# A change to a kernel

A Trainium2 kernel in Tile. Each change is traced through the code before it is run; then its result is given, and at the end why.

## The inputs

From the reference program:

~~~python
D_MODEL = 1024
BATCH = 1
SEQ = 512
DEPTH = 1
N_MEM = 256
NSA_WIDTH = D_MODEL // 2
HG_WIDTH = D_MODEL - NSA_WIDTH
NSA_HEAD_DIM = 64
NSA_HEADS = NSA_WIDTH // NSA_HEAD_DIM
NSA_KV_GROUPS = 2
NSA_HPG = NSA_HEADS // NSA_KV_GROUPS
CMP_BLOCK = 32
CMP_STRIDE = 16
CMP_HIDDEN = 256
SEL_BLOCK = 64
SEL_TOP_N = 16
WINDOW = 512
Q_BLOCK = 128
FORCE_BONUS = 1.0e4
HG_KEY_DIM = 128
HG_VAL_DIM = 128
HG_HEADS = HG_WIDTH // HG_VAL_DIM
HG_CHUNK = 64
XA_HEADS = 4
XA_HEAD_DIM = D_MODEL // XA_HEADS
MOE_GROUPS = 4
MOE_EXPERTS_PER_GROUP = 8
MOE_N_EXPERTS = MOE_GROUPS * MOE_EXPERTS_PER_GROUP
MOE_TOP_K = 2
MOE_D_FF = 512
MOE_BLOCK = 128
DEEPNORM_ALPHA = (2.0 * DEPTH) ** 0.25
DEEPNORM_BETA = (8.0 * DEPTH) ** -0.25
LN_EPS = 1e-5
RMS_EPS = 1e-6
NEG_INF = -1e30
NSA_Q_COLS = NSA_HEADS * NSA_HEAD_DIM
NSA_KV_COLS = NSA_KV_GROUPS * NSA_HEAD_DIM
NSA_GATE_COLS = NSA_HEADS * 3
HG_QF_COLS = HG_HEADS * HG_KEY_DIM
HG_IV_COLS = HG_HEADS * HG_VAL_DIM
~~~

The reference program's inputs, by name, type and shape:

~~~text
x: float32 [1, 512, 1024]
mem: float32 [1, 256, 1024]
w_in: float32 [1, 1024, 3352]
cmp_pe_k: float32 [1, 32, 64]
cmp_pe_v: float32 [1, 32, 64]
cmp_w1_k: float32 [1, 2048, 256]
cmp_w2_k: float32 [1, 256, 64]
cmp_w1_v: float32 [1, 2048, 256]
cmp_w2_v: float32 [1, 256, 64]
nsa_norm_g: float32 [1, 512]
hg_lb_logits: float32 [2, 512]
hg_norm_g: float32 [1, 128]
w_out: float32 [1, 1024, 1024]
ln1_g: float32 [1, 1024]
ln1_b: float32 [1, 1024]
xa_wq: float32 [1, 1024, 1024]
xa_wk: float32 [1, 1024, 1024]
xa_wv: float32 [1, 1024, 1024]
xa_wo: float32 [1, 1024, 1024]
ln2_g: float32 [1, 1024]
ln2_b: float32 [1, 1024]
moe_w_group: float32 [1, 1024, 4]
moe_b_group: float32 [1, 4]
moe_w_expert: float32 [1, 1024, 32]
moe_b_expert: float32 [1, 32]
moe_w_gate: float32 [1, 32, 1024, 512]
moe_w_up: float32 [1, 32, 1024, 512]
moe_w_down: float32 [1, 32, 512, 1024]
ln3_g: float32 [1, 1024]
ln3_b: float32 [1, 1024]
~~~

## The kernel

This version passes the check below. Parts that the changes do not touch are left out, as marked.

~~~python
from contextlib import ExitStack
from itertools import zip_longest
import numpy as np
import concourse.bacc as bacc
import concourse.bass as bass
import concourse.tile as tile
from concourse import mybir
from concourse.bass_utils import run_bass_kernel_spmd
F32 = mybir.dt.float32
F32R = mybir.dt.float32r
BF16 = mybir.dt.bfloat16
I32 = mybir.dt.int32
U8 = mybir.dt.uint8
AF = mybir.ActivationFunctionType
OP = mybir.AluOpType
AX = mybir.AxisListType
P = 128
S = 512
D = 1024
NT = S // P
KD = D // P
NEG = -1e30
ALPHA = 2.0 ** 0.25
LN_EPS = 1e-5
RMS_EPS = 1e-6
NE = 32
SLOTS = 2 * S
# ... lines 28 to 30 left out
NOWHERE = 65536.0
FITS = "a block starts below the number of token-expert pairs, 1024"
def body(ctx, tc, A, out):
    nc = tc.nc
    V, SC, PO, PE, SP = nc.vector, nc.scalar, nc.gpsimd, nc.tensor, nc.sync
    const = ctx.enter_context(tc.tile_pool(name="const", bufs=1))
    lnp = ctx.enter_context(tc.tile_pool(name="lnp", bufs=4))
    psum = ctx.enter_context(tc.tile_pool(name="psum", bufs=1, space=bass.MemoryType.PSUM))
    cA = ctx.enter_context(ExitStack())
    cna = cA.enter_context(tc.tile_pool(name="cna", bufs=1))
    soft = cA.enter_context(tc.tile_pool(name="soft", bufs=2))
    strm = cA.enter_context(tc.tile_pool(name="strm", bufs=3))
    one = cA.enter_context(tc.tile_pool(name="one", bufs=1))
# ... lines 44 to 46 left out
    def slot(tag, name, shape, dt=F32):
# ... lines 48 to 51 left out
    def bank(name, tag=None):
        if tag is None:
            tag = ("ps", "pj", "ps", "ph", "ps", "pj", "ps", "ph")[turn[0] % 8]
            turn[0] += 1
        return psum.tile([P, 512], F32, name=name, tag=tag, bufs=BANKS[tag])
    def f(ap):
        return ap.bitcast(F32)
    def mm(o, l, r, start, stop):
        PE.matmul(o, l, r, start=start, stop=stop, skip_group_check=True)
# ... lines 61 to 64 left out
    def parts(hi, lo, src, scale=None):
# ... lines 66 to 76 left out
    PO.iota(jmp, pattern=[[1, P]], base=0, channel_multiplier=-1, allow_small_or_imprecise_dtypes=True)
    ident = const.tile([P, P], F32, name="ident")
    V.tensor_scalar(ident, jmp, 0.0, None, op0=OP.is_equal)
    identb = cna.tile([P, P], BF16, name="identb")
    V.tensor_scalar(identb, jmp, 0.0, None, op0=OP.is_equal)
    maskb = cna.tile([P, P], BF16, name="maskb")
    V.tensor_scalar(maskb, jmp, 0.0, NEG, op0=OP.is_gt, op1=OP.mult)
    before = const.tile([P, P], BF16, name="before")
    V.tensor_scalar(before, jmp, 0.0, None, op0=OP.is_gt)
    ones = cna.tile([P, P], F32, name="ones")
    PO.memset(ones, 1.0)
    epsr = const.tile([P, 2], F32, name="epsr")
# ... lines 89 to 132 left out
        for _ in proj_parts(ws, rhs, outs):
# ... lines 134 to 143 left out
    def halves_of_banks(name, n, tag=None):
        bs = [bank(name, tag) for _ in range(n // 2)]
# ... lines 146 to 184 left out
    ps = bank("pssm")
# ... lines 186 to 222 left out
    w1 = []
    for jq, tg in enumerate(("r0", "r1", "r2", "x1")):
        w1.append(slot(tg, f"w1{jq}", [2, 4, 256]))
        for s, nm in enumerate(("k", "v")):
# ... lines 227 to 231 left out
    bs, os_ = halves_of_banks("psv", NT)
# ... lines 233 to 239 left out
    ps = bank("psg2")
# ... lines 241 to 244 left out
    SC.activation(G, G, AF.Exp, scale=-1.0)
    V.tensor_scalar(G, G, 1.0, None, op0=OP.add)
# ... lines 247 to 259 left out
    w2 = []
    for s, nm in enumerate(("k", "v")):
# ... lines 262 to 274 left out
    V.tensor_scalar(hu, hu, 0.044715, 1.0, op0=OP.mult, op1=OP.add)
    V.tensor_tensor(hu, hu, hid, OP.mult)
    V.tensor_scalar(hu, hu, -20.0, None, op0=OP.max)
    SC.activation(hu, hu, AF.Exp, scale=-2.0 * float(np.sqrt(2.0 / np.pi)))
    V.tensor_scalar(hu, hu, 1.0, None, op0=OP.add)
    V.reciprocal(hu, hu)
    V.tensor_tensor(hid, hid, hu, OP.mult)
    ps = bank("pshT", "ph")
    for c in range(2):
        PE.transpose(ps[:, c * P:(c + 1) * P], hid[:, c * P:(c + 1) * P], ident)
    hT = spare[:, 256:512].rearrange("p (c t) -> p c t", t=P)
# ... lines 286 to 289 left out
    ps = bank("pskc", "ph")
# ... lines 291 to 294 left out
    for hh in range(8):
# ... lines 296 to 301 left out
        ps = bank("psvc", "ph")
# ... lines 303 to 308 left out
    PO.iota(cval, pattern=[[P, NT], [-16, 32]], base=-31, channel_multiplier=1, allow_small_or_imprecise_dtypes=True)
    V.tensor_scalar(cval, cval, 0.0, None, op0=OP.is_ge)
# ... lines 311 to 315 left out
        ps = bank("psct", "ph")
# ... lines 317 to 320 left out
    for i in range(NT):
        ps = bank("psc2", "ph")
# ... lines 323 to 325 left out
        st = soft.tile([P, 3, 8], F32, name="sct")
# ... lines 327 to 337 left out
        ps = bank("psc3", "ph")
# ... lines 339 to 344 left out
    def nsa_pair(hp, fill=None):
# ... lines 346 to 348 left out
        for b in range(2):
            for r in range(2):
                h = 2 * hp + r
                Pt = soft.tile([P, 1280], F32, name="Pt")
                st = soft.tile([P, 3, 4], F32, name="st")
                for i in range(NT):
# ... lines 355 to 362 left out
                    SC.activation(Pt[:, offp[i]:offp[i] + n], ps[:, 0:n], AF.Exp, bias=st[:, 0, i:i + 1],
                                  accum_out=st[:, 1, i:i + 1])
# ... lines 365 to 368 left out
                for i in range(NT):
                    n = (i + 1) * P
                    V.tensor_scalar(Pt[:, offp[i]:offp[i] + n], Pt[:, offp[i]:offp[i] + n], st[:, 2, i:i + 1], None,
                                    op0=OP.mult)
                PT = soft.tile([P, 1280], F32, name="PT", bufs=3)
                for js in ((0,), (1, 3), (2,)):
                    ps = bank("pspt", "ps")
                    c = 0
                    for j in js:
                        for i in range(j, NT):
                            t = PE.transpose(ps[:, c:c + P], Pt[:, offp[i] + j * P:offp[i] + (j + 1) * P], ident)
                            if fill and i == 0:
                                tc.keep_in_program_order(t)
                            c += P
                    o0 = offt[js[0]]
                    (V.tensor_copy if js[0] == 1 else SC.copy)(PT[:, o0:o0 + c], ps[:, 0:c])
                PTs[r] = PT
                yield
            for j in range(NT):
                for r in range(2):
                    n = (NT - j) * P
                    mm(oT[r * 64:(r + 1) * 64, j * P:S], VN[:, j, b * P + g * 64:b * P + g * 64 + 64],
                       PTs[r][:, offt[j]:offt[j] + n], b == 0 and j == 0, False)
        mm(oT, VC[:, g, hp % 2, :], PcT[:, g, :], False, True)
        SC.copy(ON[:, hp, :], oT)
    Q0 = slot("x0", "Q0", [4, S])
    F_ = slot("r0", "F", [4, S])
    K_ = slot("r1", "K", [4, S])
    def hgrn_f():
        for c in range(2):
            pf = [bank("psf", "pj") for _ in range(2)]
            proj_T(ws, x_rhs, pf)
            hs = slice(2 * c, 2 * c + 2)
            for n in range(2):
                V.tensor_scalar(K_[:, 2 * c + n, :], pf[n], -43.0, None, op0=OP.max)
            SC.activation(K_[:, hs], K_[:, hs], AF.Exp, scale=-1.0)
            SC.activation(K_[:, hs], K_[:, hs], AF.Ln, bias=1.0)
            SC.activation(K_[:, hs], K_[:, hs], AF.Exp, scale=-1.0)
            for n in range(2):
# ... lines 408 to 410 left out
                V.tensor_scalar(K_[:, h], K_[:, h], lb[:, 1, h:h + 1], -1.0, op0=OP.subtract, op1=OP.mult)
    def hgrn_q():
        for c in range(2):
            pf = [bank("psq", "pj") for _ in range(2)]
            proj_T(ws, x_rhs, pf)
            for n in range(2):
                SC.copy(Q0[:, 2 * c + n], pf[n])
    HI = slot("r4", "HI", [NT, 512])
    def hgrn_i():
        for c in range(2):
            bs, os_ = halves_of_banks("psi", NT, "pj")
            proj_N(ws, x_lhs, os_)
            for n in range(2):
                SC.copy(HI[:, 2 * n:2 * n + 2, c * 256:(c + 1) * 256], bs[n].rearrange("p (i c) -> p i c", c=256))
    KL = K_
    OH = Q0
    def hgrn_head(h):
        ATT = cna.tile([P, 1280], F32, name="ATT", bufs=2)
        AD = ATT[:, 0:S].rearrange("p (a t) -> p a t", t=P)
        PO.memset(AD, 0.0)
        def level_out(n, lhs, rhs):
            ps = bank("psl", "ph")
            for a in range(4):
                ts = slice(a * P, (a + 1) * P)
                mm(ps[:, ts], lhs[:, ts], rhs[:, ts], a == 0, a == 3)
            V.copy_predicated(AD, lm[:, n, :].unsqueeze(1).to_broadcast([P, 4, P]),
# ... lines 437 to 440 left out
        for n in range(7):
# ... lines 442 to 447 left out
            V.tensor_tensor(q2[:, :, m:2 * m], q2[:, :, m:2 * m], c2[:, :, 0:1].to_broadcast([P, nb, m]), OP.mult)
            PO.tensor_tensor(k2[:, :, 0:m], k2[:, :, 0:m], c2[:, :, 1:2].to_broadcast([P, nb, m]), OP.mult)
# ... lines 450 to 452 left out
            yield
        QK = soft.tile([P, 3, P], F32, name="QK", tag="Pt")
        Qx, Kx = QK[:, 0:2], QK[:, 2]
        SC.copy(Qx[:, 0, :], qu[:, 2 * P:3 * P])
# ... lines 457 to 459 left out
        ps = bank("psx", "ph")
        mm(ps[:, 0:P], kl[:, 0:P], qu[:, P:2 * P], True, False)
        mm(ps[:, P:3 * P], Kx, qx, False, False)
        mm(ps[:, 3 * P:4 * P], kl[:, 2 * P:3 * P], qu[:, 3 * P:4 * P], False, True)
        ps2 = bank("psx2", "ph")
        mm(ps2[:, 0:2 * P], kl[:, P:2 * P], qx, True, True)
        SC.copy(ATT[:, 4 * P:8 * P], ps)
        SC.copy(ATT[:, 8 * P:10 * P], ps2[:, 0:2 * P])
        po = bank("pso", "ph")
        for j in range(NT):
            hi = HI[:, j, h * P:(h + 1) * P]
            mm(po[:, j * P:(j + 1) * P], hi, AD[:, j, :], j == 0, False)
            if j < 3:
                c = (4 * P, 8 * P, 7 * P)[j]
                mm(po[:, (j + 1) * P:S], hi, ATT[:, c:c + (3 - j) * P], False, j == 2)
        SC.copy(OH[:, h, :], po)
    QU = slot("r2", "QU", [4, S])
    def nsa(hp):
        for _ in nsa_pair(hp):
            pass
    def hgrn(*heads):
        for _ in zip_longest(*[hgrn_head(h) for h in heads]):
            pass
# ... lines 483 to 490 left out
    HG = slot("q0", "HG", [4, S])
    SG = slot("t3", "SG", [4, S])
    def gates():
        for c in range(2):
            pf = [bank("psgt", "pj") for _ in range(2)]
            yield from proj_parts(ws, x_rhs, pf)
# ... lines 497 to 499 left out
    for _ in range(EARLY):
        next(fill)
    hgrn(2, 3)
    def rms(rr, pr, n):
        SC.activation(rr, pr, AF.Ln, scale=1.0 / n, bias=epsr[:, 0:1])
        SC.activation(rr, rr, AF.Exp, scale=-0.5)
    SQ = slot("r1", "SQ", [4, S])
    RR = slot("r4", "RR", [4, S])
    for h in range(4):
        PO.tensor_tensor(SQ[:, h], OH[:, h], OH[:, h], OP.mult)
        pr = bank("psr2", "ph")
        mm(pr, ones, SQ[:, h], True, True)
        rms(RR[:, h], pr, 128)
        V.scalar_tensor_tensor(OH[:, h, :], OH[:, h, :], hgg, RR[:, h], op0=OP.mult, op1=OP.mult)
    HH, HL, NH = (slot(f"t{r}", f"mix{r}", [4, S], F32R) for r in range(3))
    NL = slot("q1", "NL", [4, S], F32R)
    def wcols(nm):
        return [[A[nm][0][:, c * 256:(c + 1) * 256]] for c in range(4)]
    def gated():
        for h in range(0, 4, 2):
            hs = slice(h, h + 2)
            V.tensor_scalar(SG[:, hs], HG[:, hs], -43.0, None, op0=OP.max)
            SC.activation(SG[:, hs], SG[:, hs], AF.Exp, scale=-1.0)
            SC.activation(SG[:, hs], SG[:, hs], AF.Ln, bias=1.0)
            SC.activation(SG[:, hs], SG[:, hs], AF.Exp, scale=-1.0)
            V.tensor_tensor(SG[:, hs], SG[:, hs], HG[:, hs], OP.mult)
            V.tensor_tensor(OH[:, hs], OH[:, hs], SG[:, hs], OP.mult)
            SC.copy(HH[:, hs], OH[:, hs])
            V.tensor_tensor(HL[:, hs], OH[:, hs], f(HH[:, hs]), OP.subtract)
    wo_ = stream(wcols("w_out"), halves=[(0, 1), (1, 1), (0, 0), (1, 0), (2, 1), (2, 0), (3, 1), (3, 0)])
    om = {}
    def out_half(c, hi, lo, first, ends=None):
        w = next(wo_)
        if first:
            om[c] = halves_of_banks("psm", NT, ("pj", "ph", None, None)[c])[1]
        for i, o in enumerate(om[c]):
            ts = slice(i * P, (i + 1) * P)
            for k in range(4):
                mm3(o, hi[:, k, ts], lo[:, k, ts], w[:, 0, k, :], w[:, 1, k, :], first and k == 0 and i % 2 == 0,
                    not first and k == 3)
            if ends:
                ends(i)
            yield
    def fills():
        n = 0
        for _ in fill:
            n += 1
            yield
        gated()
        for _ in ws:
            pass
        for c in range(2):
            yield from out_half(c, HH, HL, True)
    fl = fills()
    def steps():
        for n in FILLS:
            for _ in range(n):
                next(fl)
            yield
    for _ in nsa_pair(3, steps()):
        pass
    for _ in fl:
        pass
    pr = bank("psr", "ps")
    for c in range(4):
        sq = soft.tile([P, S], F32, name="sq", tag="PT", bufs=3)
        if c < 3:
            PO.tensor_tensor(sq, ON[:, c], ON[:, c], OP.mult)
        else:
            SC.activation(sq, ON[:, c], AF.Square)
        mm(pr, ones, sq, c == 0, c == 3)
    rr = soft.tile([P, S], F32, name="rr", tag="PT", bufs=3)
    rms(rr, pr, 512)
    for c in range(4):
# ... lines 574 to 579 stand in the diff
        return t
    stats = {}
    def statistics(xs, i, c, key, n):
        if (key, i) not in stats:
            stats[key, i] = lnp.tile([P, 4, 6], F32, name="bst")[:, 0:n, :]
        V.bn_stats(stats[key, i][:, c, :], xs)
    def residual(xs, ps, i, c, key):
        V.scalar_tensor_tensor(xs, xs, ALPHA, ps, op0=OP.mult, op1=OP.add)
        statistics(xs, i, c, key, 4)
    def moments(i, key):
        ag = lnp.tile([P, 4], F32, name="bag")
        mean, rs = ag[:, 0:1], ag[:, 2:3]
        V.bn_aggr(ag[:, 0:2], stats[key, i].rearrange("p a b -> p (a b)"))
        V.tensor_scalar(mean, mean, -1.0, None, op0=OP.mult)
        SC.activation(rs, ag[:, 1:2], AF.Ln, bias=epsr[:, 1:2])
        SC.activation(rs, rs, AF.Exp, scale=-0.5)
        return mean, rs, ag[:, 3:4]
    def normalise(xt, mean, rs, shift, gb, spare=False):
        if spare:
            V.tensor_tensor(shift, mean, rs, OP.mult)
            SC.activation(xt, xt, AF.Identity, scale=rs, bias=shift)
            PO.tensor_tensor(xt, xt, gb[:, 0, :], OP.mult)
            PO.tensor_tensor(xt, xt, gb[:, 1, :], OP.add)
        else:
            V.scalar_tensor_tensor(xt, xt, mean, gb[:, 0, :], op0=OP.add, op1=OP.mult)
            V.scalar_tensor_tensor(xt, xt, rs, gb[:, 1, :], op0=OP.mult, op1=OP.add)
    x1 = [slot(f"x{a}", f"x1{a}", [2, D]) for a in range(2)]
    for i in range(NT):
        SP.dma_start(x1[i // 2][:, i % 2, :], A["x"][0, i * P:(i + 1) * P, :])
    gb1 = bcast_rows(slot("r2", "gb1", [2, D]), ("ln1_g", "ln1_b"))
    def tok(x, i):
        return x[i // 2][:, i % 2, :]
    for c, half in ((0, 0), (1, 0), (2, 1), (2, 0), (3, 1), (3, 0)):
        cs = slice(c * 256, (c + 1) * 256)
        for _ in out_half(c, *((HH, HL, True) if half else (NH, NL, False)),
                          None if half else lambda i: residual(tok(x1, i)[:, cs], om[c][i], i, c, 1)):
            pass
    for _ in wo_:
        pass
    for i in range(NT):
        normalise(tok(x1, i), *moments(i, 1), gb1)
    mn = slot("r3", "mn", [2, D])
    for m in range(2):
        SP.dma_start(mn[:, m, :], A["mem"][0, m * P:(m + 1) * P, :])
    mT = [slot(f"r{4 + r}", f"mT{r}", [KD, 256], F32R) for r in range(2)]
    for m in range(2):
        for a in range(2):
            ps = bank("psmt")
            for k in range(4):
                PE.transpose(ps[:, k * P:(k + 1) * P], mn[:, m, (4 * a + k) * P:(4 * a + k + 1) * P], ident)
            ks, ts = slice(4 * a, 4 * a + 4), slice(m * P, (m + 1) * P)
            parts(mT[0][:, ks, ts], mT[1][:, ks, ts], ps.rearrange("p (k t) -> p k t", t=P))
    XV = [slot(f"r{r}", f"XV{r}", [2, D], F32R) for r in range(2)]
    ws = stream(wcols("xa_wv") + wcols("xa_wk") + wcols("xa_wq"))
    for c in range(4):
        bs, os_ = halves_of_banks("psxv", 2)
        proj_N(ws, lambda r, n, m: mT[r][:, n, m * P:(m + 1) * P], os_)
        cs = slice(c * 256, (c + 1) * 256)
        parts(XV[0][:, :, cs], XV[1][:, :, cs], bs[0].rearrange("p (m c) -> p m c", c=256))
    x1T = [[slot(f"t{2 * r + a}", f"x1T{r}{a}", [4, S], F32R) for a in range(2)] for r in range(2)]
    for i in range(NT):
        for a in range(2):
            ps = bank("pst")
            for k in range(4):
                PE.transpose(ps[:, k * P:(k + 1) * P], tok(x1, i)[:, (4 * a + k) * P:(4 * a + k + 1) * P], ident)
            ts = slice(i * P, (i + 1) * P)
            parts(x1T[0][a][:, :, ts], x1T[1][a][:, :, ts], ps.rearrange("p (k t) -> p k t", t=P))
    XK = [slot(f"k{r}", f"XK{r}", [KD, 256], F32R) for r in range(2)]
    for c in range(4):
        ps = [bank("psxk") for _ in range(2)]
# ... lines 650 to 653 left out
    for h in range(4):
        XQ = slot(f"q{h % 2}", "XQ", [2, 2, S], F32R)
        pq = [bank("psxq", "pj") for _ in range(2)]
# ... lines 657 to 660 left out
        st = soft.tile([P, 3, 4], F32, name="st")
        for i in range(NT):
            ps = bank("psxs", "ps")
            for kk in range(2):
                n = 2 * h + kk
                ts = slice(i * P, (i + 1) * P)
                mm3(ps[:, 0:256], XQ[:, 0, kk, ts], XQ[:, 1, kk, ts], XK[0][:, n, :], XK[1][:, n, :], kk == 0, kk == 1)
            V.tensor_reduce(st[:, 0, i:i + 1], ps[:, 0:256], AX.X, OP.max, negate=True)
            SC.activation(Px[:, i, :], ps[:, 0:256], AF.Exp, bias=st[:, 0, i:i + 1], accum_out=st[:, 1, i:i + 1])
        V.reciprocal(st[:, 2, :], st[:, 1, :])
        V.tensor_tensor(Px, Px, st[:, 2, :].unsqueeze(2).to_broadcast([P, NT, 256]), OP.mult)
        PXT = [soft.tile([P, 1280], F32R, name=f"PXT{r}", tag="PT", bufs=3)[:, 0:1024].rearrange("p (m t) -> p m t", t=S)
               for r in range(2)]
        for m in range(2):
            ps = bank("psxp", "ph")
            for i in range(NT):
                PE.transpose(ps[:, i * P:(i + 1) * P], Px[:, i, m * P:(m + 1) * P], ident)
            parts(PXT[0][:, m, :], PXT[1][:, m, :], ps)
        xo = slot(f"r{2 + h}", "XO", [2, 2, S], F32R)
        for kk in range(2):
            n = 2 * h + kk
            ps = bank("psxo", "ph")
            for m in range(2):
                cs = slice(n * P, (n + 1) * P)
                mm3(ps, XV[0][:, m, cs], XV[1][:, m, cs], PXT[0][:, m, :], PXT[1][:, m, :], m == 0, m == 1)
            parts(xo[:, 0, kk, :], xo[:, 1, kk, :], ps)
        XO.append(xo)
    for _ in ws:
        pass
    cR.close()
    wsrc = [(e, kind, hf) for e in range(NE) for kind in "gud" for hf in range(2)]
    W = {}
    ringA = ctx.enter_context(tc.tile_pool(name="ringA", bufs=1, side="right", reuse_waits="tile"))
    ring = [(ringA, n) for n in range(RING_A)]
    cT = ctx.enter_context(ExitStack())
    rt = cT.enter_context(tc.tile_pool(name="rt", bufs=1, side="right", reuse_waits="tile"))
    cL = ctx.enter_context(ExitStack())
    late = cL.enter_context(tc.tile_pool(name="late", bufs=1, side="right", reuse_waits="tile"))
    sent = [0]
    def next_place(shape, name):
        pool, place = ring[sent[0] % len(ring)]
        sent[0] += 1
        return pool.tile([P] + shape, F32, name=name, tag=f"w{place}")
    def pump(n=6):
        for e, kind, hf in wsrc[sent[0]:sent[0] + n]:
            t = next_place([2, D] if kind == "d" else [4, FF], f"w{kind}")
            if kind == "d":
                src = A["moe_w_down"][0, e, hf * 256:(hf + 1) * 256, :]
            else:
                src = A["moe_w_gate" if kind == "g" else "moe_w_up"][0, e, hf * 512:(hf + 1) * 512, :]
            SP.dma_start(t, src.rearrange("(p k) c -> p k c", p=P))
            W[e, kind, hf] = t
    def more(ctx, name, places):
        assert sent[0] == len(ring)
        pool = ctx.enter_context(tc.tile_pool(name=name, bufs=1, reuse_waits="tile"))
# ... lines 716 to 720 left out
    SP.dma_start(wr[:, :, 0:4], A["moe_w_group"][0].rearrange("(k p) c -> p k c", p=P))
    SP.dma_start(wr[:, :, 4:36], A["moe_w_expert"][0].rearrange("(k p) c -> p k c", p=P))
    SP.dma_start(br[:, 0:4], A["moe_b_group"].to_broadcast([P, 4]))
    SP.dma_start(br[:, 4:36], A["moe_b_expert"].to_broadcast([P, 32]))
    gbt = late.tile([P, 4, P], F32, name="gbt", tag="x2T", bufs=2)[0:16, 0, :]
    for n, nm in enumerate(("ln2_g", "ln2_b")):
        SP.dma_start(gbt[8 * n:8 * n + 8, :], A[nm].rearrange("o (k p) -> (o k) p", p=P))
    ps = bank("psgb", "ph")
    PE.transpose(ps[:, 0:16], gbt, ident[:16, :16])
    gcol, sums = scratch[:, 324:340], scratch[:, 340:412]
    V.tensor_copy(gcol, ps[:, 0:16])
    for n in (1, 0):
        t = wr if n == 0 else scratch[:, 412:700].rearrange("p (k c) -> p k c", c=36)
        V.tensor_tensor(t, wr, gcol[:, 8 * n:8 * n + 8].unsqueeze(2).to_broadcast([P, 8, 36]), OP.mult)
        V.tensor_reduce(sums[:, 36 * (1 - n):36 * (2 - n)], t.rearrange("p k c -> p c k"), AX.X, OP.add)
    ps = bank("pssum", "ph")
    mm(ps[:, 0:72], ones, sums, True, True)
# ... lines 738 to 740 left out
    PO.memset(onesb, 1.0)
    route = Router(nc, rt, scratch[:, 412:])
    gb2 = bcast_rows(slot("r0", "gb2", [2, D]), ("ln2_g", "ln2_b"))
    ws = stream(wcols("xa_wo"), place={7: "r1"})
# ... lines 745 to 747 left out
    for c in range(2):
        bs, os_ = halves_of_banks("psm", NT)
        cs = slice(c * 256, (c + 1) * 256)
        proj_N(ws, o_lhs, os_, lambda i: residual(tok(x2, i)[:, cs], os_[i], i, c, 2))
    w4 = [next(ws) for _ in range(4)]
    for _ in ws:
        pass
    pump(RING_A)
    x2d = ctx.enter_context(tc.tile_pool(name="x2d", bufs=1, space=bass.MemoryType.DRAM)).tile([S, D], F32, name="x2d")
    pslg = bank("pslg", "ph")
    def logits(i, a):
        xt = late.tile([P, 4, P], F32, name="x2T", bufs=2)
        ps = bank("psxt", "pj")
        for k in range(4):
            PE.transpose(ps[:, k * P:(k + 1) * P], tok(x2, i)[:, (4 * a + k) * P:(4 * a + k + 1) * P], ident)
        SC.copy(xt, ps.rearrange("p (k t) -> p k t", t=P))
        for k in range(4):
            mm(pslg[:, i * 36:i * 36 + 36], xt[:, k, :], wr[:, 4 * a + k, :], a == 0 and i == 0 and k == 0, a == 1 and k == 3)
    for i in range(NT):
        logits(i, 0)
    for i in range(NT):
        ps = bank("psm", "ps")
        for c in range(2):
            for k in range(KD):
                w = w4[2 * c + k // 4]
                mm3(ps[:, c * 256:(c + 1) * 256], o_lhs(0, k, i), o_lhs(1, k, i), w[:, 0, k % 4, :], w[:, 1, k % 4, :],
                    c == 0 and k == 0, c == 1 and k == KD - 1)
        for c in range(2):
            residual(tok(x2, i)[:, (2 + c) * 256:(3 + c) * 256], ps[:, c * 256:(c + 1) * 256], i, 2 + c, 2)
        logits(i, 1)
        mean, rs, shift = moments(i, 2)
        lg = route.lg[:, i, :]
        V.scalar_tensor_tensor(lg, sums[:, 36:72], mean, pslg[:, i * 36:i * 36 + 36], op0=OP.mult, op1=OP.add)
        V.scalar_tensor_tensor(lg, lg, rs, br, op0=OP.mult, op1=OP.add)
        if i % 2:
            route(i - 1, i + 1)
        normalise(tok(x2, i), mean, rs, shift, gb2, True)
        PO.dma_start(x2d[i * P:(i + 1) * P, :], tok(x2, i))
    cA.close()
    cL.close()
    moe(ctx, tc, A, out, x2, x2d, locals())
class Router:
    def __init__(self, nc, pool, scratch):
        self.nc = nc
        used = [0]
        def t(n, shape, dt=F32):
            return pool.tile([P] + shape, dt, name=n, bufs=1)
        def s(n):
            used[0] += n
            return scratch[:, used[0] - n:used[0]]
        self.io = s(32)
        nc.gpsimd.iota(self.io, pattern=[[1, 32]], base=0, channel_multiplier=0, allow_small_or_imprecise_dtypes=True)
        self.ion = {}
        for n in (4, 32):
            self.ion[n] = s(n)
            nc.vector.tensor_scalar(self.ion[n], self.io[:, 0:n], -float(n), None, op0=OP.add)
        self.ohg = s(4 * NT).rearrange("p (i n) -> p i n", n=4)
        self.em, self.tmp, self.b1, self.b2 = (s(32 * NT).rearrange("p (i n) -> p i n", n=32) for _ in range(4))
        self.idx = s(NT)
        self.lg = t("lg", [NT, 36])
        self.oh = t("oh", [2, NT, 32])
        self.asg, self.below = (t(n, [NT, 32], BF16) for n in ("asg", "below"))
        self.gm, self.m1, self.m2 = (t(n, [NT]) for n in ("gm", "m1", "m2"))
    def __call__(self, i0, i1):
        V, s, k = self.nc.vector, slice(i0, i1), i1 - i0
        def bc(ap, n):
            return ap[:, s].unsqueeze(2).to_broadcast([P, k, n])
        def row(ap, n):
            return ap.unsqueeze(1).to_broadcast([P, k, n])
        def first(vals, mx, n, oh, after=None):
            t = self.tmp[:, s, 0:n]
            V.tensor_tensor(t, vals, bc(mx, n), OP.is_equal)
            V.scalar_tensor_tensor(t, t, -float(n), row(self.io[:, 0:n], n), op0=OP.mult, op1=OP.add)
            V.tensor_reduce(self.idx[:, s], t, AX.X, OP.min)
            V.tensor_tensor(oh[:, s], row(self.ion[n], n), bc(self.idx, n), OP.is_equal)
            if after is not None:
                V.tensor_tensor(after, row(self.ion[n], n), bc(self.idx, n), OP.is_gt)
        gl, el, em = self.lg[:, s, 0:4], self.lg[:, s, 4:36], self.em[:, s]
        V.tensor_reduce(self.gm[:, s], gl, AX.X, OP.max)
        first(gl, self.gm, 4, self.ohg)
        V.tensor_scalar(self.ohg[:, s], self.ohg[:, s], -1.0, -NEG, op0=OP.add, op1=OP.mult)
        V.tensor_tensor(em.rearrange("p i (g e) -> p i g e", e=8), el.rearrange("p i (g e) -> p i g e", e=8),
                        self.ohg[:, s].unsqueeze(3).to_broadcast([P, k, 4, 8]), OP.add)
        V.tensor_reduce(self.m1[:, s], em, AX.X, OP.max)
        oh1, oh2 = self.oh[:, 0], self.oh[:, 1]
        first(em, self.m1, 32, oh1, self.b1[:, s])
        V.scalar_tensor_tensor(em, oh1[:, s], 3.0 * NEG, em, op0=OP.mult, op1=OP.add)
        V.tensor_reduce(self.m2[:, s], em, AX.X, OP.max)
        first(em, self.m2, 32, oh2, self.b2[:, s])
        V.tensor_tensor(self.asg[:, s], oh1[:, s], oh2[:, s], OP.add)
        V.tensor_tensor(self.below[:, s], self.b1[:, s], self.b2[:, s], OP.add)
def moe(ctx, tc, A, out, x2, x2d, env):
    nc = tc.nc
    V, SC, PO, PE, SP = nc.vector, nc.scalar, nc.gpsimd, nc.tensor, nc.sync
# ... lines 842 to 862 stand in the diff
    PO.memset(XG[:, :, SLOTS:SLOTS + P], 0.0)
    oh, asg = route.oh, route.asg
    psr = bank("psr", "ph")
    for i in range(NT):
        o = psr[:, i * 32:(i + 1) * 32]
        for j in range(i):
            mm(o, onesb, asg[:, j, :], False, False)
        mm(o, before, asg[:, i, :], i == 0, False)
        for j in range(NT):
            mm(o, onesb, route.below[:, j, :], False, False)
    for c, t in ((128, asg), (160, route.below)):
        for j in range(NT):
            mm(psr[:, c:c + 32], onesb, t[:, j, :], False, c == 160 and j == NT - 1)
    pos = gp.tile([P, 2, NT, 32], F32, name="pos")
    d = gp.tile([P, 2, NT], F32, name="d")
    V.tensor_tensor(pos, oh, psr[:, 0:128].rearrange("p (i e) -> p i e", e=32).unsqueeze(1).to_broadcast([P, 2, NT, 32]), OP.mult)
    V.tensor_reduce(d, pos, AX.X, OP.add)
    ge = gp.tile([P, 9, 2 * NT], F32, name="ge")
    V.tensor_tensor(ge, d.rearrange("p n i -> p (n i)").unsqueeze(1).to_broadcast([P, 9, 2 * NT]),
                    c128.unsqueeze(2).to_broadcast([P, 9, 2 * NT]), OP.is_ge)
    sl = gp.tile([P, 2 * NT], F32, name="sl")
    V.tensor_reduce(sl, ge[:, 1:9].rearrange("p c n -> p n c"), AX.X, OP.add)
    V.scalar_tensor_tensor(sl, sl, -128.0, d.rearrange("p n i -> p (n i)"), op0=OP.mult, op1=OP.add)
    V.tensor_tensor(ge[:, 0:8], ge[:, 0:8], ge[:, 1:9], OP.subtract)
    ohs = gp.tile([P, 2 * NT, P], BF16, name="ohs")
    tc_ = gp.tile([P, 2 * NT, 8, 2], BF16, name="tc")
    ps = bank("psid", "ph")
    for n in range(2):
        r = slice(n * NT, n * NT + NT)
# ... lines 892 to 898 stand in the diff
    V.tensor_copy(t2, ps[:, 0:16].rearrange("p (c h) -> p c h", h=2))
    V.tensor_tensor(idx, t2[:, :, 0], t2[:, :, 1], OP.add)
    xgs = []
    for c in range(8):
        xg = gp.tile([P, D], F32, name="xg", bufs=6)
        PO.indirect_dma_start(out=xg, out_offset=None, in_=x2d, in_offset=bass.IndirectOffsetOnAxis(ap=idx[:, c:c + 1], axis=0))
        xgs.append(xg)
    V.tensor_copy(cnt, psr[:, 128:192].rearrange("p (a e) -> p a e", e=32))
    V.tensor_copy(regs[:, 0, :], cnt[0:1, 1])
    V.tensor_copy(regs[:, 1, :], cnt[0:1, 0])
    for c, xg in enumerate(xgs):
        for a in range(2):
            ps = bank("psgt", ("ps", "pj")[a])
            for k in range(4):
                PE.transpose(ps[:, k * P:(k + 1) * P], xg[:, a * 512 + k:(a + 1) * 512:4], ident)
            (SC.copy if a else V.tensor_copy)(XG[:, 4 * a:4 * a + 4, c * P:(c + 1) * P],
                                              ps.rearrange("p (k t) -> p k t", t=P))
# ... lines 916 to 930 stand in the diff
    V.tensor_reduce(gs, gl, AX.X, OP.add)
# ... lines 932 to 953 stand in the diff
        else:
            ps = bank("psgu", "pj")
            gate, up = ps[:, 0:256], ps[:, 256:512]
            hs = hs[:, 0:256]
        for c, kind in enumerate("gu"):
            for k in range(KD):
                w = W[e, kind, k // 4][:, k % 4, :]
                if M == P:
                    mm(ps[kind], xe[:, k, :], w, k == 0, k == KD - 1)
                else:
                    for q in range(2):
                        mm(ps[q * 64:q * 64 + 64, c * 256:c * 256 + 256], xe[:, k, 0:64], w[:, q * 256:q * 256 + 256],
                           k == 0 and c == 0, k == KD - 1 and c == 1)
            if c == 0:
                SC.activation(hs, gate, AF.Silu)
                yield
        V.tensor_tensor(hs, hs, up, OP.mult)
        yield
        pt = bank("psht", "ph")
        n = 4 * M
        if M == P:
            for c in range(4):
                PE.transpose(pt[:, c * P:(c + 1) * P], hs[:, c // 2 * 256 + c % 2:(c // 2 + 1) * 256:2], ident)
        else:
# ... lines 978 to 1001 stand in the diff
        return nc.values_load(regs[0:1, n, e:e + 1], min_val=0, max_val=top, skip_runtime_bounds_check_because=FITS,
                              engines=engines)
    def gather(xe, off, M):
# ... lines 1005 to 1048 stand in the diff
            mine = n, off
            next(now)
            if last:
# ... lines 1052 to 1124 stand in the diff
        "ln3_g", "ln3_b"]
def build(nc, shapes):
    aps = {n: nc.dram_tensor(f"in_{n}_dram", shapes[n], F32, kind="ExternalInput").ap() for n in ARGS}
    o = nc.dram_tensor("out_0_dram", (1, S, D), F32, kind="ExternalOutput").ap()
    with tile.TileContext(nc) as tc, ExitStack() as ctx:
        pass
        body(ctx, tc, aps, o)
def kernel(**inputs):
    arrays = {n: np.ascontiguousarray(inputs[n]) for n in ARGS}
    nc = bacc.Bacc("TRN2", target_bir_lowering=False, num_devices=1)
    build(nc, {n: a.shape for n, a in arrays.items()})
    r = run_bass_kernel_spmd(nc, [{f"in_{n}_dram": a for n, a in arrays.items()}], core_ids=[0])
    return r.results[0]["out_0_dram"]
~~~

## The check

Each version is built for the chip and then run in the instruction-level simulator with its race detector on. The run must end, and the outputs must be finite and agree with the reference within bounds. A version can fail by a data race, a semaphore race, a deadlock, NaN or inf, wrong values, a read of memory that it has not written, or a refusal by the build. The simulator fills memory that was never written with NaN and refuses most reads of bytes that still belong to an earlier tile. Tile gives a tile its slot at its first write; tiles of one tag take their slots in the order in which the code first writes them, while other ready work may be reordered; a deadlock over slots is found when the kernel is built. The race detector takes semaphore waits and drains, with what follows from them, as order. Queue order serves between TensorE's matmuls and transposes, except in the row-tile case below; on another engine it does not order a compute instruction's write after an earlier compute instruction's read, whatever the distance. It also counts as data races, when nothing orders them, two engines on one PSUM bank and 32-partition quadrant, reads included; two matmuls from different row tiles of one tiling mode into one bank and quadrant; and two Pool instructions in which different Q7 cores both read or both write the same 16 partitions, the cores being counted from each operand's start partition. A wait on an engine's compute instruction covers its earlier compute instructions. Most reads of SBUF or PSUM bytes last written under another tensor's name are refused, padding included.

## Change 1, to the kernel above

~~~diff
--- before.py
+++ after.py
@@ -574,6 +574,9 @@
         V.scalar_tensor_tensor(ON[:, c, :], ON[:, c, :], nsag[:, c:c + 1], rr, op0=OP.mult, op1=OP.mult)
         SC.copy(NH[:, c], ON[:, c])
         V.tensor_tensor(NL[:, c], ON[:, c], f(NH[:, c]), OP.subtract)
+    yd = ctx.enter_context(tc.tile_pool(name="yd", bufs=1, space=bass.MemoryType.DRAM)).tile([SLOTS, D], F32, name="yd")
+    for n in range(2):
+        SC.dma_start(yd[n * S:(n + 1) * S, :], A["x"][0])
     def bcast_rows(t, names):
         for n, nm in enumerate(names):
             SP.dma_start(t[:, n, :], A[nm].to_broadcast([P, D]))
@@ -842,21 +845,28 @@
     bank, ident, before, onesb, f = (env[k] for k in ("bank", "ident", "before", "onesb", "f"))
     tok, mm, pump, W, route, epsr = (env[k] for k in ("tok", "mm", "pump", "W", "route", "epsr"))
     env["more"](ctx, "ringB", RING_B)
+    yd = env["yd"]
     mc = ctx.enter_context(tc.tile_pool(name="mc", bufs=1, reuse_waits="tile"))
     XG = mc.tile([P, KD, SLOTS + P], F32, name="XG")
     regs = mc.tile([1, 2, 32], I32, name="regs")
-    row = mc.tile([P, 2, NT], I32, name="row")
     cnt = mc.tile([P, 2, 32], F32, name="cnt")
-    to = mc.tile([64, NE], I32, name="to")
     base = mc.tile([P, 8], F32, name="base")
-    weight = mc.tile([P, 2, NT], F32, name="weight")
+    ios = mc.tile([P, P], F32, name="ios")
+    PO.iota(ios, pattern=[[1, P]], base=0, channel_multiplier=0, allow_small_or_imprecise_dtypes=True)
+    pair = mc.tile([P, 2 * NT, 32], F32, name="pair")
+    rank = mc.tile([P, 2 * NT], F32, name="rank")
+    vals = mc.tile([P, 3, 2 * NT], F32, name="vals")
+    eps3 = mc.tile([P, 1], F32, name="eps3")
+    PO.memset(eps3, LN_EPS / ALPHA ** 2)
     ms = ctx.enter_context(tc.tile_pool(name="ms", bufs=1, reuse_waits="tile"))
     cG = ExitStack()
     gp = cG.enter_context(tc.tile_pool(name="gp", bufs=1, reuse_waits="tile"))
     c128 = gp.tile([P, 9], F32, name="c128")
     PO.iota(c128, pattern=[[P, 9]], base=0, channel_multiplier=0, allow_small_or_imprecise_dtypes=True)
-    ios = gp.tile([P, P], BF16, name="ios")
-    PO.iota(ios, pattern=[[1, P]], base=0, channel_multiplier=0, allow_small_or_imprecise_dtypes=True)
+    iosb = gp.tile([P, P], BF16, name="iosb")
+    PO.iota(iosb, pattern=[[1, P]], base=0, channel_multiplier=0, allow_small_or_imprecise_dtypes=True)
+    c1 = gp.tile([P, P], F32, name="c1")[0:1]
+    PO.memset(c1, 1.0)
     tid = gp.tile([P, NT, 2], BF16, name="tid")
     PO.iota(tid[:, :, 0], pattern=[[0, NT]], base=0, channel_multiplier=1, allow_small_or_imprecise_dtypes=True)
     PO.iota(tid[:, :, 1], pattern=[[P, NT]], base=0, channel_multiplier=0, allow_small_or_imprecise_dtypes=True)
@@ -892,7 +902,7 @@
         V.tensor_tensor(tc_[:, r], ge[:, 0:8, r].rearrange("p c i -> p i c").unsqueeze(3).to_broadcast([P, NT, 8, 2]),
                         tid.unsqueeze(2).to_broadcast([P, NT, 8, 2]), OP.mult)
         for i in range(n * NT, n * NT + NT):
-            V.tensor_scalar(ohs[:, i], ios, sl[:, i:i + 1], None, op0=OP.is_equal)
+            V.tensor_scalar(ohs[:, i], iosb, sl[:, i:i + 1], None, op0=OP.is_equal)
             mm(ps[:, 0:16], ohs[:, i], tc_[:, i].rearrange("p c h -> p (c h)"), i == 0, i == 2 * NT - 1)
     idx = gp.tile([P, 8], I32, name="idx")
     t2 = gp.tile([P, 8, 2], F32, name="t2")
@@ -916,15 +926,10 @@
     bi = gp.tile([P, 8], I32, name="bi")
     PO.iota(bi, pattern=[[64, 8]], base=0, channel_multiplier=1)
     V.tensor_copy(base, bi)
-    tf = gp.tile([64, 2, NE], F32, name="tf")
-    V.tensor_scalar(tf[:, 0], cnt[0:64, 0], base[0:64, 0:1], NOWHERE, op0=OP.is_le, op1=OP.mult)
-    V.tensor_scalar(tf[:, 1], cnt[0:64, 1], base[0:64, 0:1], None, op0=OP.add)
-    V.tensor_tensor(to, tf[:, 0], tf[:, 1], OP.add)
-    V.tensor_copy(row, d)
     def bc(ap, n):
         return ap.unsqueeze(2).to_broadcast([P, NT, n])
     gs, gw, ex = (gp.tile([P, NT], F32, name=f"r{n}") for n in range(3))
-    w1, w2 = weight[:, 0], weight[:, 1]
+    w1, w2 = vals[:, 2, 0:NT], vals[:, 2, NT:2 * NT]
     gl = route.lg[:, :, 0:4]
     V.tensor_tensor(gl, gl, bc(route.gm, 4), OP.subtract)
     SC.activation(gl, gl, AF.Exp)
@@ -932,22 +937,87 @@
     V.reciprocal(gw, gs)
     V.tensor_tensor(ex, route.m2, route.m1, OP.subtract)
     SC.activation(ex, ex, AF.Exp)
-    V.tensor_scalar(w1, ex, 1.0, None, op0=OP.add)
+    V.tensor_scalar(w1, ex, 1.0, ALPHA, op0=OP.add, op1=OP.mult)
     V.reciprocal(w1, w1)
     V.tensor_tensor(w1, w1, gw, OP.mult)
     V.tensor_tensor(w2, w1, ex, OP.mult)
+    tf = gp.tile([P, NT], F32, name="tf")
+    PO.iota(tf, pattern=[[P, NT]], base=0, channel_multiplier=1, allow_small_or_imprecise_dtypes=True)
+    ohp = oh.rearrange("p n i e -> p (n i) e")
+    posp = pos.rearrange("p n i e -> p (n i) e")
+    V.tensor_tensor(posp, ohp, cnt[:, 1].unsqueeze(1).to_broadcast([P, 2 * NT, 32]), OP.mult)
+    V.tensor_reduce(rank, posp, AX.X, OP.add)
+    V.tensor_tensor(rank, d.rearrange("p n i -> p (n i)"), rank, OP.subtract)
+    V.tensor_copy(pair, ohp)
+    for n in range(2):
+        r = slice(n * NT, n * NT + NT)
+        V.tensor_copy(vals[:, 0, r], tf)
+        V.tensor_copy(vals[:, 1, r], d[:, 1 - n])
+    gb3 = []
+    for nm in ("ln3_g", "ln3_b"):
+        line = gp.tile([P, D], F32, name="line", tag="xg", bufs=6)[0:1]
+        SP.dma_start(line, A[nm])
+        for h in range(2):
+            t = bank("psgb", "ps")
+            mm(t, c1, line[:, h * 512:h * 512 + 512], True, True)
+            gb3.append(t)
     cG.close()
     env["cT"].close()
     env["more"](ctx, "ringC", RING_C)
-    yd = ctx.enter_context(tc.tile_pool(name="yd", bufs=1, space=bass.MemoryType.DRAM)).tile([2 * S, D], F32, name="yd")
-    scattered = []
-    def scatter(Y, idx):
-        t = PO.indirect_dma_start(out=yd, out_offset=bass.IndirectOffsetOnAxis(ap=idx, axis=0), in_=Y, in_offset=None,
-                                  bounds_check=2 * S - 1, oob_is_err=False)
-        for o in scattered:
-            tc.declare_no_dep(t.ins, o, reason="rows of other slots")
-        scattered.append(t.ins)
-    def block(e, xe, hs, hT, Y, idx, M):
+    def tables(n):
+        return (ms.tile([P, KD, P], F32, name="ox"), ms.tile([P, 512], F32, name="oh"), ms.tile([P, 4, n], F32, name=f"t{n}"),
+                ms.tile([P, n], F32, name=f"w{n}"), ms.tile([P, 3, n], I32, name=f"to{n}"))
+    def table(e0, n, first, room):
+        own = base[:, first // 64:first // 64 + 1]
+        v, o, t, w, to = room
+        v = v.rearrange("p k t -> p (k t)")[:, 0:24 * n].rearrange("p (j v e) -> p j v e", v=3, e=n)
+        for c in range(3):
+            V.tensor_tensor(v[:, :, c], pair[:, :, e0:e0 + n], vals[:, c].unsqueeze(2).to_broadcast([P, 2 * NT, n]), OP.mult)
+        ps = bank("pst", "ph")
+        for j in range(0, 2 * NT, 4):
+            V.tensor_scalar(sr[:, j:j + 4], rank[:, j:j + 4], -float(first), None, op0=OP.add)
+            for k in range(4):
+                V.tensor_scalar(o[:, k * P:(k + 1) * P], ios, sr[:, j + k:j + k + 1], None, op0=OP.is_equal)
+                mm(ps[:, 0:3 * n], o[:, k * P:(k + 1) * P], v[:, j + k].rearrange("p v e -> p (v e)"), j + k == 0,
+                   j + k == 2 * NT - 1)
+        tok_, other, w_ = (ps[:, c * n:c * n + n] for c in range(3))
+        count, start = cnt[:, 0, e0:e0 + n], cnt[:, 1, e0:e0 + n]
+        none, early, place, no = (t[:, c] for c in range(4))
+        V.tensor_copy(w, w_)
+        V.tensor_scalar(none, count, own, None, op0=OP.is_le)
+        V.tensor_scalar(place, start, own, None, op0=OP.add)
+        V.tensor_tensor(early, other, place, OP.is_gt)
+        V.tensor_tensor(no, none, early, OP.is_ge)
+        V.scalar_tensor_tensor(to[:, 0], no, NOWHERE, place, op0=OP.mult, op1=OP.add)
+        V.tensor_tensor(no, none, early, OP.max)
+        V.scalar_tensor_tensor(to[:, 1], no, NOWHERE, tok_, op0=OP.mult, op1=OP.add)
+        V.scalar_tensor_tensor(to[:, 2], no, NOWHERE, other, op0=OP.mult, op1=OP.add)
+        return lambda e, M: (w[0:M, e - e0:e - e0 + 1], *(to[0:M, c, e - e0:e - e0 + 1] for c in range(3)))
+    def indirect(out, in_, to=None, of=None, top=S):
+        PO.indirect_dma_start(out=out, in_=in_, out_offset=to and bass.IndirectOffsetOnAxis(ap=to, axis=0),
+                              in_offset=of and bass.IndirectOffsetOnAxis(ap=of, axis=0), bounds_check=top - 1, oob_is_err=False)
+    def room_for_rows():
+        return tuple(ms.tile([P, n], F32, name=t) for t, n in (("xr", D), ("Y", D), ("st", 16)))
+    def rows(at, M, room):
+        xr, Y, st = room
+        indirect(xr[0:M], x2d, of=at[2])
+        indirect(Y[0:M], yd, of=at[3], top=SLOTS)
+        return *room, at
+    def complete(x, st, at, M):
+        mean, var, rs = st[:, 12:13], st[:, 13:14], st[:, 14:15]
+        for h in range(2):
+            V.bn_stats(st[:, 6 * h:6 * h + 6], x[:, h * 512:h * 512 + 512])
+        V.bn_aggr(st[:, 12:14], st[:, 0:12])
+        SC.activation(rs, var, AF.Sqrt, bias=eps3[0:M])
+        for h in range(2):
+            xh = x[:, h * 512:h * 512 + 512]
+            V.scalar_tensor_tensor(xh, xh, mean, gb3[h][0:M], op0=OP.subtract, op1=OP.mult)
+        V.reciprocal(rs, rs)
+        for h in range(2):
+            xh = x[:, h * 512:h * 512 + 512]
+            V.scalar_tensor_tensor(xh, xh, rs, gb3[2 + h][0:M], op0=OP.mult, op1=OP.add)
+        indirect(out[0], x, to=at[2])
+    def block(e, xe, hs, hT, M):
         if M == P:
             ps = {"g": bank("psg", "pj"), "u": bank("psu", "pj")}
             gate, up = ps["g"], ps["u"]
@@ -978,24 +1048,29 @@
             for j in range(2):
                 PE.transpose(pt[:, j * P:(j + 1) * P], hs[:, j:256:2], ident)
         V.tensor_copy(hT[:, 0:n], pt[:, 0:n])
-        yield
+        xr, Y, st, at = yield
+        x, y = xr[0:M], Y[0:M]
+        w = at[0]
+        V.tensor_tensor(x, x, y, OP.add)
         if M == P:
             for h in range(2):
-                ps = bank("psy", "ps")
+                ps = bank("psy", "ph")
                 hh = slice(h * 512, h * 512 + 512)
                 for c in range(4):
                     mm(ps, hT[:, c * P:(c + 1) * P], W[e, "d", c // 2][:, c % 2, hh], c == 0, c == 3)
-                (V.tensor_copy if h else SC.copy)(Y[:, hh], ps)
+                SC.activation(y[:, hh], ps, AF.Copy, scale=w)
         else:
-            ps = bank("psy", "ps")
+            ps = bank("psy", "ph")
             for c in range(4):
                 o = c % 2 * P + c // 2 * 64
                 for q in range(2):
                     mm(ps[q * 64:q * 64 + 64, :], hT[:, o:o + 64], W[e, "d", c // 2][:, c % 2, q * 512:q * 512 + 512],
                        c == 0, c == 3)
             for q in range(2):
-                SC.copy(Y[0:64, q * 512:q * 512 + 512], ps[q * 64:q * 64 + 64, :])
-        scatter(Y[0:M, :], idx[0:M, :])
+                SC.activation(y[:, q * 512:q * 512 + 512], ps[q * 64:q * 64 + 64, :], AF.Copy, scale=w)
+        indirect(yd, y, to=at[1], top=SLOTS)
+        V.tensor_tensor(x, x, y, OP.add)
+        complete(x, st[0:M], at, M)
         yield
     COMPUTE = [mybir.EngineType.PE, mybir.EngineType.DVE, mybir.EngineType.Activation, mybir.EngineType.Pool]
     def reg(n, e, top, engines):
@@ -1005,44 +1080,34 @@
         off = nc.s_assert_within(off, 0, SLOTS, skip_runtime_bounds_check_because=FITS)
         V.tensor_copy(xe[:, :, 0:M], XG[:, :, bass.ds(off, M)])
         return xe
-    def rows(e, b):
-        bs = ms.tile([P, 2], F32, name="bs")
-        first = base[:, 2 * b + 1:2 * b + 2]
-        V.tensor_tensor(bs[:, 1:2], cnt[:, 0, e:e + 1], first, OP.is_le)
-        V.tensor_tensor(bs[:, 0:1], cnt[:, 1, e:e + 1], first, OP.add)
-        idx = ms.tile([P, 1], I32, name="idx", bufs=4)
-        V.scalar_tensor_tensor(idx, bs[:, 1:2], NOWHERE, bs[:, 0:1], op0=OP.mult, op1=OP.add)
-        return idx
-    def later_blocks(e, n, off, b=0, tiles=None):
+    def later_blocks(e, n, off, b=0, room=None):
         with tc.If(n > 64 + b * P):
-            tiles = tiles or (ms.tile([P, KD, P], F32, name="ox"), ms.tile([P, 512], F32, name="oh"),
-                              ms.tile([P, D], F32, name="oy"))
-            xe, hs, y = tiles
-            hT = xe[:, 0:4, :].rearrange("p k t -> p (k t)")
+            room = room or (tables(1), room_for_rows())
+            xe, hs = room[0][0:2]
+            at = table(e, 1, 64 + b * P, room[0])
             def all_of(M):
-                for _ in block(e, gather(xe, off + (64 + b * P), M), hs, hT, y, rows(e, b), M):
-                    pass
+                gather(xe, off + (64 + b * P), M)
+                now = block(e, xe, hs, xe[:, 0:4, :].rearrange("p k t -> p (k t)"), M)
+                for _ in range(3):
+                    next(now)
+                now.send(rows(at(e, M), M, room[1]))
             if b == 0:
                 with tc.If(n > P) as many:
                     all_of(P)
-                    later_blocks(e, n, off, 1, tiles)
+                    later_blocks(e, n, off, 1, room)
                 with many.Else():
                     all_of(64)
             else:
                 all_of(P)
                 if b < 3:
-                    later_blocks(e, n, off, b + 1, tiles)
+                    later_blocks(e, n, off, b + 1, room)
     def numbers(e):
         return reg(0, e, SLOTS, [mybir.EngineType.DVE]), reg(1, e, S, COMPUTE)
-    ys = []
     def first_block(e, off):
-        if e % 2 == 0:
-            ys.append(ms.tile([P, D], F32, name="Y", bufs=2))
         hs, hT = (ms.tile([P, 256], F32, name=t) for t in ("hs", "hT"))
-        r = e % 2 * 64
-        return block(e, gather(ms.tile([P, KD, 64], F32, name="xe", bufs=2), off, 64), hs, hT, ys[-1][r:r + 64, :],
-                     to[:, e:e + 1], 64)
+        return block(e, gather(ms.tile([P, KD, 64], F32, name="xe"), off, 64), hs, hT, 64)
     with tc.manual_schedule(engines=set(COMPUTE)):
+        sr = ms.tile([P, 2 * NT], F32, name="sr")
         off, n = numbers(0)
         last, now = None, first_block(0, off)
         for e in range(NE):
@@ -1052,73 +1117,21 @@
                 next(last)
             if e < NE - 1:
                 off, n = numbers(e + 1)
+                next(now)
                 following = first_block(e + 1, off)
-            next(now)
+            if e == 0:
+                at = table(0, NE, 0, tables(NE))
             if last:
-                next(last)
+                last.send(lines)
                 pump(2)
+            if e == NE - 1:
+                next(now)
             later_blocks(e, *mine)
             pump(4)
+            lines = rows(at(e, 64), 64, room_for_rows())
             last, now = now, following
-    place = env["next_place"]
-    x3 = [place([2, D], "x3") for _ in range(2)]
-    gb3 = place([2, D], "gb3")
-    g3, b3 = gb3[:, 0, :], gb3[:, 1, :]
-    line = place([2, D], "line")[0:1]
-    one = place([P], "one")[0:1]
-    root = ms.tile([P, 1], F32, name="root")
-    for n, nm in enumerate(("ln3_g", "ln3_b")):
-        SP.dma_start(line[:, n, :], A[nm])
-    for i in range(NT - 1):
-        SP.dma_start(tok(x3, i), x2d[i * P:(i + 1) * P, :])
-    V.memset(one, 1.0)
-    def last_down():
-        for _ in last:
-            pass
-        behind = tc.keep_in_program_order
-        behind(PO.dma_start(tok(x3, NT - 1), x2d[(NT - 1) * P:NT * P, :]))
-        behind(SC.activation(root, epsr[:, 1:2], AF.Sqrt))
-        for n in range(2):
-            for h in range(2):
-                ps = bank("psgb3", "ps")
-                hh = slice(h * 512, h * 512 + 512)
-                behind(PE.matmul(ps, one, line[:, n, hh], start=True, stop=True))
-                behind(V.tensor_copy(gb3[:, n, hh], ps))
-        for i in range(NT):
-            behind(SC.activation(tok(x3, i), tok(x3, i), AF.Copy, scale=ALPHA))
-    last_down()
-    yg = [place([2, D], "yg") for _ in range(NT)]
-    for i in range(NT):
-        for n in range(2):
-            PO.indirect_dma_start(out=yg[i][:, n, :], out_offset=None, in_=yd,
-                                  in_offset=bass.IndirectOffsetOnAxis(ap=row[:, n, i:i + 1], axis=0))
-    for i in range(NT):
-        xt = tok(x3, i)
-        st = ms.tile([P, 4], F32, name="st", bufs=4)
-        mean, rs, shift = st[:, 0:1], st[:, 1:2], st[:, 2:3]
-        V.scalar_tensor_tensor(xt, yg[i][:, 0, :], weight[:, 0, i:i + 1], xt, op0=OP.mult, op1=OP.add)
-        V.scalar_tensor_tensor(xt, yg[i][:, 1, :], weight[:, 1, i:i + 1], xt, op0=OP.mult, op1=OP.add, accum_out=mean)
-        V.tensor_scalar(mean, mean, -1.0 / D, None, op0=OP.mult)
-        SC.activation(yg[i][:, 0, :], xt, AF.Square, bias=mean, accum_out=rs)
-        SC.activation(rs, rs, AF.Sqrt, scale=1.0 / D, bias=epsr[:, 1:2])
-        if i < 2:
-            V.reciprocal(rs, rs)
-            V.tensor_tensor(shift, mean, rs, OP.mult)
-            SC.activation(xt, xt, AF.Identity, scale=rs, bias=shift)
-            PO.tensor_tensor(xt, xt, g3, OP.mult)
-            if i == 0:
-                PO.tensor_tensor(xt, xt, b3, OP.add)
-                SP.dma_start(out[0, i * P:(i + 1) * P, :], xt)
-        else:
-            V.scalar_tensor_tensor(xt, xt, mean, g3, op0=OP.add, op1=OP.mult)
-            V.reciprocal(rs, rs)
-            for h in range(2):
-                hh = slice(h * 512, h * 512 + 512)
-                V.scalar_tensor_tensor(xt[:, hh], xt[:, hh], rs, b3[:, hh], op0=OP.mult, op1=OP.add)
-                SP.dma_start(out[0, i * P:(i + 1) * P, hh], xt[:, hh])
-    xt = tok(x3, 1)
-    tc.keep_in_program_order(V.tensor_tensor(xt, xt, b3, OP.add))
-    tc.keep_in_program_order(SC.dma_start(out[0, P:2 * P, :], xt))
+        next(last)
+        last.send(lines)
 ARGS = ["x", "mem", "w_in", "cmp_pe_k", "cmp_pe_v", "cmp_w1_k", "cmp_w2_k", "cmp_w1_v", "cmp_w2_v", "nsa_norm_g",
         "hg_lb_logits", "hg_norm_g", "w_out", "ln1_g", "ln1_b", "xa_wq", "xa_wk", "xa_wv", "xa_wo", "ln2_g", "ln2_b",
         "moe_w_group", "moe_b_group", "moe_w_expert", "moe_b_expert", "moe_w_gate", "moe_w_up", "moe_w_down",
~~~

### Trace

1. The hunks, in order.
- Hunk 1: new DRAM tile `yd` [1024, 1024], filled by two ACT-queue DMAs from `A["x"][0]`.
- Hunk 2: `row`, `to` and `weight` go. `ios` (F32), `pair`, `rank`, `vals`, `eps3`, `iosb` and `c1` come.
- Hunk 3: `ohs` compares with `iosb`.
- Hunk 4: `tf` for scatter indices goes, and weights move into `vals[:, 2]`.
- Hunk 5: weights are divided by ALPHA. It adds `rank`, `pair`, four PSUM banks `gb3` of tag "ps", and `tables`, `table`, `indirect`, `rows`, `complete`.
- Hunk 6: `block` receives `xr, Y, st, at` by `send`, `psy` moves to tag "ph", and rows go to `yd` or `out`.
- Hunks 7 and 8: `later_blocks`, `first_block` and the expert loop are rewired, `xe` drops to one buffer, and the final combine goes.

2. Does `yd` reach `moe`, and do the shapes fit? It is a local of `body` before `moe(..., locals())`, and `env["yd"]` reads it. Each half is [512, 1024], as is `A["x"][0]`. Both halves cover rows 0 to 1023, so no later gather meets an unwritten DRAM row. Closed.

3. Slot arithmetic. `d` is the global slot of a pair, `cnt[:, 1]` the expert's start and `cnt[:, 0]` its count. `rank = d - start`. In `table`, `o[p, m]` is 1 where `rank - first == m`, and `v` is masked by `pair`, so each output row m sums at most one pair. It gives the token (up to 511), the other slot (up to 1023) and the weight. For n = 32, `v` takes 24*32 = 768 of 1024 columns, and the output 96 of 512. For n = 1, `own` is column (64+128b)/64 = 1, 3, 5, 7 for b = 0..3, which lies inside `base` [P, 8]. Closed.

4. Which rows are masked? `early` is 1 where the other slot is higher.
- `is_ge(none, early)` gives 0 only for none = 0, early = 1, so `to[:, 0]` names a `yd` row only for an early row.
- `max(none, early)` is 0 only for a real row whose partner came earlier. `to[:, 1]` (token) and `to[:, 2]` (other slot) are in range only there; elsewhere 65536 is added.

The returned tuple is (w, place, token, other), so `at[1]`, `at[2]` and `at[3]` match their uses. Closed.

5. Numbers. `w1 = gw / ((1+ex)*ALPHA)` and `w2 = w1*ex`. The block forms x2 + y_other + y_own, which is the old sum over ALPHA. LayerNorm of it with `LN_EPS / ALPHA ** 2` equals the old result. Two `bn_stats` of 512 fill `st[:, 0:12]` and `bn_aggr` writes 12:14. Closed.

6. Generator trips. `block` yields after Silu (1), after the multiply (2), as the `send` point (3), and at the end (4).
- Iteration 0: `next(now)`, then `next(now)` again, so block 0 stands at 2. `lines` is built last.
- Iteration 1: `next(now)` puts block 1 at 1, `next(last)` puts block 0 at 3, and `last.send(lines)` takes it to 4.
- Iteration 31: `if e == NE - 1: next(now)` replaces the skipped call. After the loop `next(last)` reaches 3 and `send` finishes.
- In `all_of`, three `next` calls then `send`.

No `send` meets a wrong yield. Closed.

7. Does the partner's row reach `yd` before it is gathered? In iteration e, `last.send(lines)` scatters block e-1. Then come `later_blocks(e)` and `rows(at(e, 64), ...)`. The two experts of a token differ, so the partner is an expert below e, whose first and later blocks have all been issued. The no-dependency declarations are gone, so each scatter and gather of `yd` is tracked. The Trainium skill says that a DMA reading another's output needs its completion semaphore, and Tile generates it for tracked tiles. Closed.

8. One-buffer tiles. The gather for `xe` of e+1 is coded after the second `next(now)`, by which time gate and up matmuls have been issued, so one buffer suffices. `xr`, `Y` and `st` for e are first written after block e-1 used them. `hs` of e+1 is written by Silu, which waits for block e's transposes. Those sit on PE after the gate matmuls, and their data was finished in the preceding iteration, so no cycle arises. Closed.

9. PSUM. `gb3` holds four "ps" banks to the end. No later bank is of tag "ps": `psy` moved to "ph", and the new `pst` is "ph". The sizes in `BANKS` are left out; the rotation gives "ps" four places of eight and "pj" and "ph" two each, which suits 4+2+2 but does not prove it. In `complete` each VectorE instruction has at most one PSUM tensor input, and in `table` the `early` and `to` lines have at most one each. Closed as far as the lines show.

10. Space. `Y` in two buffers plus `oy` was 12 KiB, and `xr` plus `Y` is 8 KiB; `xe` loses 2 KiB. `ios`, `pair` and the tables add about 3 KiB. No growth in `ms` and `mc` together. Closed.

11. ACT reads `ps[64:128]` and writes `y[0:64]` with `scale=w` on partitions 0 to 63. The input and output shift existed before. The scale is a [64, 1] pointer operand with its own address. No printed line makes it illegal.

12. Who writes `xr` before its first read? The tile comes from `room_for_rows`, which only allocates. The sole writer is `indirect(xr[0:M], x2d, of=at[2])` with `bounds_check=top - 1, oob_is_err=False`, so a row with index 65536 or more is skipped. For expert 0, `place` starts at 0 and a token's other expert is higher, hence its other slot is higher too. Every real row is early, and every row past the count is `none`. All 64 indices are out of bounds, so the gather delivers nothing. `Y` from `at[3]` is the same.

13. Does something fill them otherwise? `block` goes straight from the `yield` to `V.tensor_tensor(x, x, y, OP.add)` over all of `xr[0:M]` and `Y[0:M]`. The ScalarE writes to `y` come after this read. No memset of `xr` or `Y` stands in `rows`, `room_for_rows`, `first_block` or the loop. The `yd` prefill protects only the source. So the add reads bytes that no row delivered, in space that earlier pools used or nobody wrote.

14. Could the masks hide it? Skipped rows are not scattered to `out`, and `y` is overwritten before going to `yd`, so the final values would be right. The read itself remains. It would be accepted only if the simulator counts a skipped gather row as written and the old contents are finite; the printed lines do not settle that.

15. Weighing. Order, indices and arithmetic close. The fault met first is expert 0's first add on `xr` and `Y`, certain on every schedule by data flow. Since the bytes most likely belong to earlier tiles, a refused read is forecast; NaN is the neighbouring form. If a skipped row counts as written, the version passes, since the masks keep such rows away from `yd` and `out`.

Verdict before the run: it reads memory that it has not written, or goes out of bounds (chance of passing: 36 in 100).

### Result

The version passed the check. It also gave the right result on a Trainium2 chip.

## Why change 1 passed

A near version deadlocked:

~~~text
DeadlockException: Deadlock detected!
Tile psg_22914 (needed by I-22872, BassTileConditionalBlock from kernel.py::1081) is waiting for a slot of tag 'pj' of pool 'psum' (bufs=2); only 1 of that tag's slots is held (by psgu_22822), but this control-flow block can't start until as many are free as its body uses.
If the tiles on a line above must be live at the same time, raise bufs= for their tag or give some of them another tag.
  line 1144, in kernel: build(nc, {n: a.shape for n, a in arrays.items()})
  line 1138, in build: with tile.TileContext(nc) as tc, ExitStack() as ctx:
~~~

From that version to this one:

~~~diff
--- before.py
+++ after.py
@@ -575,4 +575,7 @@
         SC.copy(NH[:, c], ON[:, c])
         V.tensor_tensor(NL[:, c], ON[:, c], f(NH[:, c]), OP.subtract)
+    yd = ctx.enter_context(tc.tile_pool(name="yd", bufs=1, space=bass.MemoryType.DRAM)).tile([SLOTS, D], F32, name="yd")
+    for n in range(2):
+        SC.dma_start(yd[n * S:(n + 1) * S, :], A["x"][0])
     def bcast_rows(t, names):
         for n, nm in enumerate(names):
@@ -843,4 +846,5 @@
     tok, mm, pump, W, route, epsr = (env[k] for k in ("tok", "mm", "pump", "W", "route", "epsr"))
     env["more"](ctx, "ringB", RING_B)
+    yd = env["yd"]
     mc = ctx.enter_context(tc.tile_pool(name="mc", bufs=1, reuse_waits="tile"))
     XG = mc.tile([P, KD, SLOTS + P], F32, name="XG")
@@ -961,5 +965,4 @@
     env["cT"].close()
     env["more"](ctx, "ringC", RING_C)
-    yd = ctx.enter_context(tc.tile_pool(name="yd", bufs=1, space=bass.MemoryType.DRAM)).tile([2 * S, D], F32, name="yd")
     def tables(n):
         return (ms.tile([P, KD, P], F32, name="ox"), ms.tile([P, 512], F32, name="oh"), ms.tile([P, 4, n], F32, name=f"t{n}"),
@@ -1122,9 +1125,10 @@
                 last.send(lines)
                 pump(2)
+            if e == NE - 1:
+                next(now)
             later_blocks(e, *mine)
             pump(4)
             lines = rows(at(e, 64), 64, room_for_rows())
             last, now = now, following
-        next(last)
         next(last)
         last.send(lines)
~~~

The easiest break is the last trip. At e = 31, `if e < NE - 1:` is false, so its `next(now)` is skipped. Block 31 would stand at its first yield with `psgu` held, because `V.tensor_tensor(hs, hs, up, OP.mult)` still has to read `up`.

`later_blocks(e, *mine)` then opens a conditional whose M == P branch takes `psg` and `psu`, both of tag 'pj'. The message gives the deciding rule: a control-flow block "can't start until as many are free as its body uses", with bufs=2 and one slot held by `psgu_22822`. In the near version the multiply came only with the first of two `next(last)` calls after the loop, hence behind that conditional, so the wait was circular. The message's names and counts fit these lines.

Here `if e == NE - 1: next(now)` issues the up matmuls and the multiply first, so both 'pj' slots can be free. One `next(last)` remains, then `send`. Block 31 gets three `next` calls and a `send` in either version; only their place against the conditional differs. The kernel before the change had an unconditional `next(now)` before `later_blocks`.

The skipped gather rows are accepted, and `NOWHERE` in `to[:, 1]` keeps them out of `out`. An early row does go to `yd`, since `to[:, 0]` is in range for it, but `y` has by then been overwritten by `SC.activation(..., AF.Copy, scale=w)`, so nothing left by the skipped gather goes with it.

The trace in hindsight. The forecast was wrong. Steps 13 and 15 held that an add on `xr[0:M]` after a gather with no index in range reads bytes that count as unwritten. The passing run refutes the refusal. The index analysis of step 12 stands: all 64 gather indices of expert 0 are out of bounds. Step 14 was right that such rows are not scattered to `out` and that `y` is overwritten before it goes to `yd`. Step 15's remark that the masks keep such rows away from `yd` is false for early rows, which step 4 itself lets through `to[:, 0]`; there the overwrite protects `yd`. How the simulator marks such rows is not shown, so "certain on every schedule" had no basis. Whether the early `yd` fill matters to this was not run separately.

Step 6 quoted `if e == NE - 1: next(now)` but counted only yields, and left out block 1's second `next(now)` in trip 1. Step 9 counted banks without asking which 'pj' slots are live when a conditional starts. Reading `gate, up = ps[:, 0:256], ps[:, 256:512]` beside the M == P line, which takes two 'pj' banks, would have shown why that call must precede `later_blocks`. Step 8's argument for one `hs` buffer holds.

To carry over. When generator steps are moved around a Tile conditional, list for the first, a middle and the last trip which PSUM slots are still live at its start, and compare the rest with what its body uses.
